# A change to a kernel

A Trainium2 kernel in raw Bass. Each change is traced through the code before it is run; then its result is given, and at the end why.

## The inputs

From the reference program:

~~~python
D_MODEL = 1024
BATCH = 1
SEQ = 256
DEPTH = 4
HEAD_DIM = 128
N_HEADS = D_MODEL // HEAD_DIM
N_DIFF_HEADS = D_MODEL // (2 * HEAD_DIM)
D_FF = 2816
ROPE_THETA = 500000.0
ROT_DIM = HEAD_DIM // 4
Q_BLOCK = 128
N_MIXERS = 3
EPS = 1e-6
NEG = -1e30
SB_NEG = -1e4
N_SB = (DEPTH + 2) // 3
N_DIFF = (DEPTH + 1) // 3
N_FOX = DEPTH // 3
kernel_name = "hybrid_sb_diff_fox_macaron"
F32 = jnp.float32
_drawn_inputs = setup_inputs
def setup_inputs(seed: int = 0) -> dict:
    key = jax.random.key(seed)
    ks = jax.random.split(key, 13)
    D, F = D_MODEL, D_FF
    x = jax.random.normal(ks[0], (BATCH, SEQ, D), F32)
    norm_g = 1.0 + 0.02 * jax.random.normal(ks[1], (DEPTH, 3, D), F32)
    final_g = 1.0 + 0.02 * jax.random.normal(ks[2], (D,), F32)
    ffn_w_gate = jax.random.normal(ks[3], (DEPTH, 2, D, F), F32) * D ** -0.5
    ffn_w_up = jax.random.normal(ks[4], (DEPTH, 2, D, F), F32) * D ** -0.5
    ffn_w_down = jax.random.normal(ks[5], (DEPTH, 2, F, D), F32) * F ** -0.5
    w_qkv = jax.random.normal(ks[6], (DEPTH, D, 3 * D), F32) * D ** -0.5
    w_o = jax.random.normal(ks[7], (DEPTH, D, D), F32) * D ** -0.5
    diff_lambda = 0.1 * jax.random.normal(ks[8], (N_DIFF, 4, HEAD_DIM), F32)
    diff_subln_g = 1.0 + 0.02 * jax.random.normal(ks[9], (N_DIFF, 2 * HEAD_DIM), F32)
    fox_w_f = jax.random.normal(ks[10], (N_FOX, D, N_HEADS), F32) * 0.5 * D ** -0.5
    fox_b_f = 2.0 + 0.1 * jax.random.normal(ks[11], (N_FOX, N_HEADS), F32)
    return {"x": x, "norm_g": norm_g, "final_g": final_g,
            "ffn_w_gate": ffn_w_gate, "ffn_w_up": ffn_w_up, "ffn_w_down": ffn_w_down,
            "w_qkv": w_qkv, "w_o": w_o,
            "diff_lambda": diff_lambda, "diff_subln_g": diff_subln_g,
            "fox_w_f": fox_w_f, "fox_b_f": fox_b_f}
def setup_inputs(seed=0):
    import zlib
    import numpy as np
    out = dict(_drawn_inputs(seed))
    spreads = {}
    factors = {'final_g': 7.805, 'diff_subln_g': 14.876, 'fox_b_f': 31.064, 'fox_w_f': 8.0}
    for name, (base, spread) in spreads.items():
        noise = np.random.default_rng([zlib.crc32(name.encode()), seed]).standard_normal(out[name].shape)
        drawn = base * np.exp(spread * noise) if base else spread * noise
        out[name] = __import__('jax').numpy.asarray(drawn.astype(out[name].dtype))
    for name, factor in factors.items():
        out[name] = (out[name] * factor).astype(out[name].dtype)
    return out
~~~

## The kernel

This version passes the check below. Parts that the changes do not touch are left out, as marked.

~~~python
import math
from contextlib import ExitStack
import numpy as np
import concourse.bass as bass
from concourse import mybir
F32 = mybir.dt.float32
F32R = mybir.dt.float32r
ALU = mybir.AluOpType
ACT = mybir.ActivationFunctionType
AX_X = mybir.AxisListType.X
P = 128
D, T, FF, DEPTH = 1024, 256, 2816, 4
HD = 128
DT = D // P
TB = T // P
COLS = 256
CHUNK = DT * COLS
HALF = CHUNK // 2
# ... lines 19 to 24 left out
PAIRS = D // COLS
# ... lines 26 to 43 left out
TRI = T + P
# ... lines 45 to 49 left out
C_ONES, C_IDENT, C_LATER, C_CUM = 0, 128, 256, 384
C_STRICT_T, C_CAUSAL, C_COS, C_SIN = 640, 1024, 1408, 1664
C_END = 1920
# ... lines 53 to 72 left out
def constants():
# ... lines 74 to 78 left out
    c[:, C_CUM:C_CUM + P] = a[:, None] <= a[None, :]
    c[:, C_CUM + P:C_CUM + 2 * P] = 1.0
# ... lines 81 to 92 left out
def phases():
    out, chunk, ffn = [], 0, 0
    for layer in range(DEPTH):
        for part in range(3):
            att = part == 1
            out.append((layer, 3 * layer + part, chunk, att, layer if att else ffn))
# ... lines 99 to 102 left out
def plan():
    uses, loads, users, places = [], [], [], {}
    for layer, n, c0, att, no in phases():
        order = ATT_ORDER if att else FFN_ORDER
        for w, (what, j) in enumerate(order, c0):
# ... lines 108 to 129 left out
def trunk(nc, stream, x_in, gains, consts, lam_in, subln_in, wf_in, bf_in, final_in, out):
    with ExitStack() as ctx:
        def sb(name, shape, dt=F32):
            return ctx.enter_context(nc.sbuf_tensor(name, shape, dt))
        def sem(name):
            return ctx.enter_context(nc.semaphore(name))
# ... lines 136 to 141 left out
        xn = sb("xn", [P, DT, 2, T], F32R)
        raw = sb("raw", [P, RAW, CHUNK])
        w_hi = sb("w_hi", [P, RING, CHUNK], F32R)
        w_lo = sb("w_lo", [P, RING, CHUNK], F32R)
        x = sb("x", [P, TB, D])
        with ExitStack() as extra_ctx:
            extra = extra_ctx.enter_context(nc.sbuf_tensor("extra", [P, 2, CHUNK], F32))
        xg = sb("xg", [P, 2, DT, T], F32R)
        m_hi = sb("m_hi", [P, 4, T], F32R)
        m_lo = sb("m_lo", [P, 4, T], F32R)
# ... lines 152 to 154 left out
        scratch = sb("scratch", [P, 4, 2 * TRI])
        wide = sb("wide", [P, DT, TRI])
        pair_h = sb("pair_h", [P, COLS])
        idle_in = pair_h[:, 0:P]
        with ExitStack() as cst_ctx:
            cst_r = cst_ctx.enter_context(nc.sbuf_tensor("cst_r", [P, C_END], F32R))
        cst = sb("cst", [P, C_END])
        gain = sb("gain", [P, NORMS, DT])
        r_row = sb("r_row", [P, T])
        sums = sb("sums", [P, 2, TB])
        final_gain = sb("final_gain", [P, D])
        mean = sb("mean", [P, TB])
        r_col = sb("r_col", [P, TB])
        half_neg = sb("half_neg", [P, TB])
        mean_apart = sb("mean_apart", [P, TB])
        r_apart = sb("r_apart", [P, TB])
        warm = sb("warm", [P, 1])
        row_max = sb("row_max", [P, 2, TB])
        neg_max = sb("neg_max", [P, 2, TB])
        row_sum = sb("row_sum", [P, 2, TB])
        row_inv = sb("row_inv", [P, 2, TB])
        lam_q = sb("lam_q", [P, 4])
        lam_p = sb("lam_p", [P, 2])
        lam_e = sb("lam_e", [P, 2])
        lam = sb("lam", [P, 2])
        subln = sb("subln", [P, 2])
        subln_s = sb("subln_s", [P, 2])
        wf = sb("wf", [P, DT, 8])
        wf_hi = sb("wf_hi", [P, DT, 8], F32R)
# ... lines 184 to 189 stand in the diff
        raw_loaded = [sem(f"raw_loaded{i}") for i in range(RAW)]
        ones_loaded = sem("ones_loaded")
        ident_loaded, const_loaded, gain_loaded = sem("ident_loaded"), sem("const_loaded"), sem("gain_loaded")
        x_loaded = sem("x_loaded0"), sem("x_loaded1")
        hi_ready = sem("hi_ready")
        lo_ready = sem("lo_ready")
        top_used = sem("top_used")
        acc_ready = sem("acc_ready")
        x_updated = sem("x_updated")
        turned_psum, turned_ready = sem("turned_psum"), sem("turned_ready")
        xg_hi_ready, xg_ready = sem("xg_hi_ready"), sem("xg_ready")
        squares_ready = sem("squares_ready")
        mean_ready, r_col_ready = sem("mean_ready"), sem("r_col_ready")
        r_diag_ready, r_row_psum, r_row_ready = sem("r_diag_ready"), sem("r_row_psum"), sem("r_row_ready")
        gu_psum = sem("gu_psum")
        b22_loaded, form_ready = sem("b22_loaded"), sem("form_ready")
        token_sums_ready, token_hi_ready, token_lo_ready = (
            sem("token_sums_ready"), sem("token_hi_ready"), sem("token_lo_ready"))
        part_psum, part_copied, pair_sums_ready = sem("part_psum"), sem("part_copied"), sem("pair_sums_ready")
        pair_silu_ready, pair_h_ready = sem("pair_silu_ready"), sem("pair_h_ready")
        normed_ready, xn_hi_ready, xn_ready = sem("normed_ready"), sem("xn_hi_ready"), sem("xn_ready")
        gate_rest_ready, gate_ready, own_silu_ready = sem("gate_rest_ready"), sem("gate_ready"), sem("own_silu_ready")
        up_rest_ready, up_ready, own_h_ready = sem("up_rest_ready"), sem("up_ready"), sem("own_h_ready")
        silu_ready, h_ready, h_psum = sem("silu_ready"), sem("h_ready"), sem("h_psum")
        h_hi_ready, h_split = sem("h_hi_ready"), sem("h_split")
        down_used = sem("down_used")
        out_used = sem("out_used")
        v_psum, v_ready = sem("v_psum"), sem("v_ready")
        qk_psum, qk_ready = sem("qk_psum"), sem("qk_ready")
        rope_in = sem("rope_in")
        scores_psum = sem("scores_psum")
# ... lines 221 to 227 stand in the diff
        pv_psum = sem("pv_psum")
        raw_half_loaded, hi_half_ready, lo_half_ready = sem("raw_half_loaded"), sem("hi_half_ready"), sem("lo_half_ready")
        osq_ready, ovar_psum, ovar_ready, or_ready, on_ready = (
            sem("osq_ready"), sem("ovar_psum"), sem("ovar_ready"), sem("or_ready"), sem("on_ready"))
        mix_hi_ready, mix_ready = sem("mix_hi_ready"), sem("mix_ready")
# ... lines 233 to 240 stand in the diff
        y_ready, stored = sem("y_ready"), sem("stored")
        last_gained_ready, last_ready = sem("last_gained_ready"), sem("last_ready")
        ones = cst[:, C_ONES:C_ONES + P]
# ... lines 244 to 249 stand in the diff
        sin = cst[0:ROT, C_SIN:C_SIN + T]
        xg_hi, xg_lo = xg[:, 0], xg[:, 1]
        wide_flat = wide[:].rearrange("p a b -> p (a b)")
        squares = [wide_flat[:, (BANKS + i) * HALF_D:(BANKS + i + 1) * HALF_D] for i in range(2)]
        attn = work[:, 2:4, 0:TRI]
        last_gained = wide_flat[:, 0:HALF_D]
        s_a, s_b, s_c = (scratch[:, i, :].rearrange("p (h c) -> p h c", h=2) for i in range(3))
        s_c_lo, s_c_hi = (scratch_r[:, i, :].rearrange("p (h c) -> p h c", h=2) for i in (1, 3))
        head_out = scratch[:, 3, 0:2 * T]
        silu_sb = [scratch[:, 2, tb * COLS:(tb + 1) * COLS] for tb in range(TB)]
        xn_hi, xn_lo = xn[:, :, 0, :], xn[:, :, 1, :]
# ... lines 261 to 267 stand in the diff
        def raw_at(place):
            return raw[:, place, :] if place < RAW else extra[:, place - RAW, :]
        def token_sum(i):
            return wide_flat[:, i * HALF_D:(i + 1) * HALF_D]
        S1, S2, S3, S4 = 1, 0, 4, 2
        def token_hi(i):
            if i in (S1, S2):
                at = 0 if i == S1 else 2
                return scratch_r[:, at:at + 2, 2 * T:2 * TRI]
            at = 5 if i == S3 else 3
            return wide_r[:, at * HALF_D:(at + 1) * HALF_D]
        def token_part(i, k):
            at = 0 if i == S1 else 2 if i == S2 else 5 if i == S3 else 3
            if i in (S1, S2):
                hi = scratch_r[:, at + k // 2, 2 * T + k % 2 * P:2 * T + (k % 2 + 1) * P]
            else:
                hi = wide_r[:, at * HALF_D + k * P:at * HALF_D + (k + 1) * P]
            return hi, wide_r[:, i * HALF_D + k * P:i * HALF_D + (k + 1) * P]
        def proj(w, c):
            return w[:, c % RING, :].rearrange("p (k n) -> p k n", k=DT)
        def down(w, c):
# ... lines 289 to 295 left out
        def xg_part(part, bank):
            return part[:, bank // TB * FIRST_KS:(bank // TB + 1) * FIRST_KS, bank % TB * P:(bank % TB + 1) * P]
# ... lines 298 to 329 left out
        def _(sp):
            def load(i):
                place, free = LOADS[i][4:]
                if free is not None:
# ... lines 334 to 350 left out
            for i, bank in enumerate(banks_of(NORMS - 1)):
# ... lines 352 to 378 left out
        def _(act):
# ... lines 380 to 384 left out
            def hi(c):
# ... lines 386 to 391 left out
                nc.scalar.activation(w_hi[:, c % RING, :], raw_at(place), ACT.Copy).then_inc(hi_ready, 1)
            def first_hi(half):
                if half == 0:
                    act.wait_ge(raw_half_loaded, 16)
                    nc.scalar.activation(w_hi[:, 0, 0:HALF], raw[:, 0, 0:HALF], ACT.Copy).then_inc(hi_half_ready, 1)
                else:
                    act.wait_ge(raw_loaded[0], 16)
                    nc.scalar.activation(w_hi[:, 0, HALF:], raw[:, 0, HALF:], ACT.Copy).then_inc(hi_ready, 1)
# ... lines 400 to 404 left out
            def ffn(layer, n, c0, _, f):
                split_to(c0 + (4 if n else 3))
                def hidden_hi(s, bank):
                    u = f * UNITS + s
                    act.wait_ge(h_psum, f * len(HIDDEN) + HIDDEN.index(s) + 1)
                    nc.scalar.activation(m_hi[:, u % 2 * 2:u % 2 * 2 + 2, :], halves(bank), ACT.Copy).then_inc(h_hi_ready, 1)
                def normed_hi(bank):
                    act.wait_ge(normed_ready, BANKS * f + bank + 1)
                    nc.scalar.activation(xg_part(xn_hi, bank), turned_gained(bank), ACT.Copy).then_inc(xn_hi_ready, 1)
                def token_sums_hi():
                    for i, which in enumerate((S3, S1, S2, S4)):
                        act.wait_ge(token_sums_ready, BANKS * f + i + 1)
                        source = halves(token_sum(which)) if which in (S1, S2) else token_sum(which)
                        nc.scalar.activation(token_hi(which), source, ACT.Copy).then_inc(token_hi_ready, 1)
# ... lines 419 to 434 left out
                def own_step_of(s):
# ... lines 436 to 443 left out
                    nc.scalar.activation(gate_rest, own_bank(0)[:, :, T:2 * T], ACT.Copy).then_inc(gate_rest_ready, 1)
# ... lines 445 to 452 left out
                    nc.scalar.activation(up_rest, own_bank(1)[:, :, T:2 * T], ACT.Copy).then_inc(up_rest_ready, 1)
# ... lines 454 to 456 left out
                    nc.scalar.activation(m_hi[:, u % 2 * 2:u % 2 * 2 + 2, :], up_sb, ACT.Copy).then_inc(h_hi_ready, 1)
                    if after or ahead:
                        split_to(g + 7)
                def pair_step(s):
                    p, q = f * len(SEVEN) + SEVEN.index(s), c0 + FFN_ORDER.index(("b11", s))
                    def copied(part, bank, place):
                        act.wait_ge(part_psum, len(PARTS) * p + part)
                        nc.scalar.activation(place, work[:, bank, :], ACT.Copy).then_inc(part_copied, 1)
# ... lines 465 to 486 left out
                        pair_step(s)
                split_to(c0 + FFN_CHUNKS + 2)
            def attention(layer, n, c0, _, kind):
                first = layer * PAIRS
                kind = KINDS[layer]
                def values(j):
                    split_to(c0 + ATT_ORDER.index(("v", j)) + 3)
                    act.wait_ge(v_psum, first + j + 1)
                    if j == 0:
                        act.wait_ge(r_col_ready, n + 1)
                    half, tb = j // TB, j % TB
                    nc.scalar.activation(v[:, tb, half * HALF_D:(half + 1) * HALF_D], work[:, V_BANK[j], :],
                                         ACT.Identity, scale=r_col[:, tb:tb + 1]).then_inc(v_ready, 1)
                act.preload_act_table_set("natural_log_exp_and_others")
                values(0)
                values(1)
                if layer == 0:
                    act.wait_ge(lam_psum, 1)
                    nc.scalar.activation(lam_e[:], work[:, 3, 0:2], ACT.Exp).then_inc(lam_exp, 1)
                if layer == 0:
# ... lines 507 to 512 stand in the diff
                    own_step()
                    nc.scalar.activation(fg[:, 1], fg[:, 1], ACT.Exp, scale=-1.0).then_inc(act_step, 1)
                    own_step()
                    nc.scalar.activation(fg[:, 2], fg[:, 1], ACT.Ln, bias=1.0).then_inc(f_ln, 1)
                values(2)
                values(3)
                def weights(b):
                    if kind == STICK:
                        act.wait_ge(logw_ready, KINDS[:layer].count(STICK) * PAIRS + b - first + 1)
                        nc.scalar.activation(w_t[:], s_b, ACT.Exp).then_inc(w_ready, 1)
                    else:
                        maps = 1 if kind == DIFF else 2
                        act.wait_ge(mixed_psum, b + 1)
                        nc.scalar.activation(w_t[:, 0:maps], attn[:, 0:maps], ACT.Copy).then_inc(w_ready, 1)
                def mix(b):
                    act.wait_ge(pv_psum, b + 1)
                    slot = 2 * (b % 2)
                    if kind != DIFF:
                        nc.scalar.activation(m_hi[:, slot:slot + 2, :], halves(work[:, 0, :]),
                                             ACT.Copy).then_inc(mix_hi_ready, 1)
                        return
                    if b == first + PAIRS - 1:
# ... lines 535 to 539 left out
                        nc.scalar.activation(scratch[:, 2, 0:2 * T], work[:, 0, :], ACT.Square).then_inc(osq_ready, 1)
                        return
                    nc.scalar.activation(head_out, work[:, 0, :], ACT.Copy)
                    nc.scalar.activation(scratch[:, 2, 0:2 * T], work[:, 0, :], ACT.Square).then_inc(osq_ready, 1)
                def sub_norm(b):
                    act.wait_ge(ovar_ready, b - first + 1)
                    nc.scalar.activation(scratch[:, 2, 0:T], scratch[:, 2, 0:T], ACT.Ln).then_inc(act_step, 1)
                    own_step()
                    nc.scalar.activation(scratch[:, 2, 0:T], scratch[:, 2, 0:T], ACT.Exp, scale=-0.5).then_inc(or_ready, 1)
# ... lines 549 to 555 left out
                def exponentials(a):
                    act.wait_ge(scores_ready, a + 1)
                    if kind == STICK:
# ... lines 559 to 563 left out
                        act.wait_ge(stick_ready, KINDS[:layer].count(STICK) * PAIRS + a - first + 1)
                        nc.scalar.activation(s_c_hi, s_c, ACT.Copy).then_inc(stick_hi_ready, 1)
                    else:
                        for h in range(2):
                            for tb, cols in enumerate(ROWS):
# ... lines 569 to 597 left out
            def gained_hi(n, bank):
                act.wait_ge(turned_ready, BANKS * n + bank + 1)
                nc.scalar.activation(xg_part(xg_hi, bank), turned_gained(bank), ACT.Copy).then_inc(xg_hi_ready, 1)
# ... lines 601 to 628 left out
            for half in range(2):
                part = slice(half * HALF, (half + 1) * HALF)
                act.dma_start(raw[:, 0, part], stream[0, :, part]).then_inc(raw_loaded[0] if half else raw_half_loaded, 16)
# ... lines 632 to 638 left out
        def _(dve):
            split = [0]
            own = [0]
            def done(ins):
                own[0] += 1
                ins.then_inc(dve_step, 1)
                dve.wait_ge(dve_step, own[0])
            def lo(c):
                place = USES[c][3]
                dve.wait_ge(hi_ready, c + 1)
                nc.vector.tensor_tensor(w_lo[:, c % RING, :], raw_at(place), w_hi[:, c % RING, :].bitcast(F32),
                                        ALU.subtract).then_inc(lo_ready, 1)
            def form(what, q):
                no, j = USES[q][1:3]
                p = no * len(SEVEN) + SEVEN.index(j)
                place = {part: USES[q + PAIR_ORDER.index(part)][3] for part in PAIR_ORDER}
                b11, b12, b21, b22 = (raw_at(place[part]) for part in ("b11", "t3", "b21", "b22"))
                if what == "t1":
# ... lines 657 to 659 left out
                    ins = nc.vector.tensor_tensor(raw_at(SUMS), b12, b11, ALU.subtract)
                elif what == "t3":
                    dve.wait_ge(b22_loaded, 16 * (p + 1))
                    ins = nc.vector.tensor_tensor(b12, b22, b12, ALU.subtract)
# ... lines 664 to 667 left out
                else:
                    dve.wait_ge(lo_ready, q + PAIR_ORDER.index("t2") + 1)
                    ins = nc.vector.tensor_tensor(raw_at(SUMS), b21, raw_at(SUMS), ALU.subtract)
                ins.then_inc(form_ready, 1)
            def first_lo(half):
                if half == 0:
                    dve.wait_ge(hi_half_ready, 1)
                    nc.vector.tensor_tensor(w_lo[:, 0, 0:HALF], raw[:, 0, 0:HALF], w_hi[:, 0, 0:HALF].bitcast(F32),
                                            ALU.subtract).then_inc(lo_half_ready, 1)
                else:
                    dve.wait_ge(hi_ready, 1)
                    nc.vector.tensor_tensor(w_lo[:, 0, HALF:], raw[:, 0, HALF:], w_hi[:, 0, HALF:].bitcast(F32),
                                            ALU.subtract).then_inc(lo_ready, 1)
# ... lines 681 to 689 left out
            def norm_diag(n):
                dve.wait_ge(r_col_ready, n + 1)
                for tb in range(TB):
                    ins = nc.vector.tensor_scalar(r_diag[:, tb * P:(tb + 1) * P], ident, r_col[:, tb:tb + 1], None,
                                                  ALU.mult)
# ... lines 695 to 698 left out
            def ffn(layer, n, c0, _, f):
# ... lines 700 to 704 left out
                def hidden_lo(s, bank):
                    u = f * UNITS + s
                    dve.wait_ge(h_hi_ready, u + 1)
                    nc.vector.tensor_tensor(m_lo[:, u % 2 * 2:u % 2 * 2 + 2, :], halves(bank),
                                            m_hi[:, u % 2 * 2:u % 2 * 2 + 2, :].bitcast(F32),
                                            ALU.subtract).then_inc(h_split, 1)
                def normed(bank):
                    row = r_row[:, bank % TB * P:(bank % TB + 1) * P]
                    nc.vector.tensor_tensor(turned_gained(bank), turned_gained(bank),
                                            row.unsqueeze(1).broadcast_to([P, FIRST_KS, P]),
                                            ALU.mult).then_inc(normed_ready, 1)
                def normed_lo(bank):
                    dve.wait_ge(xn_hi_ready, BANKS * f + bank + 1)
                    nc.vector.tensor_tensor(xg_part(xn_lo, bank), turned_gained(bank), xg_part(xn_hi, bank).bitcast(F32),
                                            ALU.subtract).then_inc(xn_ready, 1)
                def token_sums():
                    nc.vector.tensor_tensor(token_sum(S3), token_sum(0), token_sum(1), ALU.subtract).then_inc(token_sums_ready, 1)
                    nc.vector.tensor_tensor(token_sum(S1), token_sum(1), token_sum(3), ALU.add).then_inc(token_sums_ready, 1)
                    dve.wait_ge(token_sums_ready, BANKS * f + 2)
                    nc.vector.tensor_tensor(token_sum(S2), token_sum(S1), token_sum(0), ALU.subtract).then_inc(token_sums_ready, 1)
                    dve.wait_ge(token_sums_ready, BANKS * f + 3)
                    nc.vector.tensor_tensor(token_sum(S4), token_sum(2), token_sum(S2), ALU.subtract).then_inc(token_sums_ready, 1)
                def token_sums_lo():
                    for i, which in enumerate((S3, S1, S2, S4)):
# ... lines 729 to 732 left out
                        nc.vector.tensor_tensor(low, value, high.bitcast(F32), ALU.subtract).then_inc(token_lo_ready, 1)
                def turned_step(s):
# ... lines 735 to 747 left out
                    for tb in range(TB):
                        dve.wait_ge(silu_ready, (f * TURNED + s) * TB + tb + 1)
                        nc.vector.scalar_tensor_tensor(out=h_sb[s][tb], in0=unit_bank(s, tb)[:, COLS:2 * COLS],
                                                       scalar=r_col[:, tb:tb + 1], in1=silu_sb[tb], op0=ALU.mult,
                                                       op1=ALU.mult).then_inc(h_ready, 1)
# ... lines 753 to 755 left out
                def own_step_of(s):
# ... lines 757 to 777 left out
                    nc.vector.tensor_tensor(up_sb, up_sb, gate_sb, ALU.mult).then_inc(own_h_ready, 1)
# ... lines 779 to 781 left out
                    nc.vector.tensor_tensor(m_lo[:, u % 2 * 2:u % 2 * 2 + 2, :], up_sb,
                                            m_hi[:, u % 2 * 2:u % 2 * 2 + 2, :].bitcast(F32),
                                            ALU.subtract).then_inc(h_split, 1)
# ... lines 785 to 791 left out
                def pair_step(s):
                    p, q = f * len(SEVEN) + SEVEN.index(s), c0 + FFN_ORDER.index(("b11", s))
                    def part(i):
# ... lines 795 to 797 left out
                    def hidden_of(i, place):
                        dve.wait_ge(pair_silu_ready, 4 * p + i)
                        nc.vector.tensor_tensor(place[:, 0:COLS], place[:, 0:COLS], place[:, COLS:2 * COLS],
                                                ALU.mult).then_inc(pair_h_ready, 1)
                    dve.wait_ge(part_copied, 2 * p + 1)
                    part(3)
# ... lines 804 to 806 left out
                    nc.vector.tensor_tensor(pair_h[:], work[:, 0, COLS:2 * COLS], pair_h[:], ALU.mult).then_inc(pair_h_ready, 1)
                    part(5)
# ... lines 809 to 815 left out
                    part(6)
                    summed(first_part, work[:, 1, :], first_part)
                    hidden_of(3, first_part)
                    part(7)
# ... lines 820 to 832 left out
            def attention(layer, n, c0, _, kind):
# ... lines 834 to 841 left out
                norm_row(n)
                split_to(c0 + 4)
                if layer == 0:
                    lp = lam_q[:].rearrange("p (a b) -> p a b", b=2)
                    nc.vector.tensor_tensor(lam_p[:], lp[:, :, 0], lp[:, :, 1], ALU.mult).then_inc(lam_in_ready, 1)
                if layer == 0:
                    dve.wait_ge(wf_hi_ready, 1)
                    nc.vector.tensor_tensor(wf_lo[:], wf[:], wf_hi[:].bitcast(F32), ALU.subtract).then_inc(wf_ready, 1)
                if kind == DIFF:
                    nc.vector.tensor_scalar(subln_s[:], subln[:], 1.0 - LAM_INIT, None, ALU.mult)
                    dve.wait_ge(lam_exp, 1)
                    done(nc.vector.tensor_tensor(lam[:, 0:1], lam_e[:, 0:1], lam_e[:, 1:2], ALU.subtract))
                    done(nc.vector.tensor_scalar(lam[:, 1:2], lam[:, 0:1], LAM_INIT, None, ALU.add))
                if kind == FOX:
                    dve.wait_ge(f_psum, 1)
                    for tb in range(TB):
                        ins = nc.vector.scalar_tensor_tensor(
                            out=fg[:, 0, tb, :], in0=work[:, 1, tb * 8:(tb + 1) * 8], scalar=r_col[:, tb:tb + 1],
                            in1=bf[:], op0=ALU.mult, op1=ALU.add)
                    ins.then_inc(f_ready, 1)
                    dve.wait_ge(f_ln, 1)
# ... lines 863 to 877 stand in the diff
                        for h in range(2):
                            bank = work[:, 1 if pair % 2 else 3, h * T:(h + 1) * T]
                            head = 2 * pair + h
                            nc.vector.tensor_tensor(wide[:, head, 0:P], causal[:, 0:P], bank[:, 0:P], ALU.subtract)
                            ins = nc.vector.tensor_tensor(wide[:, head, P:TRI], causal[:, P:TRI], bank, ALU.subtract)
                        ins.then_inc(bias_ready, 1)
                    dve.wait_ge(bias_ready, PAIRS)
                def scale_qk(dst, bank, count, scale):
                    dve.wait_ge(qk_psum, count)
                    nc.vector.scalar_tensor_tensor(out=dst[:], in0=halves(work[:, bank, :]), scalar=scale,
                                                   in1=both(r_row[:]), op0=ALU.mult,
                                                   op1=ALU.mult).then_inc(rope_in if kind == DIFF else qk_ready, 1)
                def rotate(dst, k):
                    turned = wide[0:ROT, 0:2, 0:T]
                    dve.wait_ge(rope_in, k)
                    done(nc.vector.stream_shuffle(turned, dst[0:ROT], HALVES_SWAPPED))
                    nc.vector.tensor_tensor(dst[0:ROT], dst[0:ROT], both(cos), ALU.mult)
                    done(nc.vector.tensor_tensor(turned, turned, both(sin), ALU.mult))
                    nc.vector.tensor_tensor(dst[0:ROT], dst[0:ROT], turned, ALU.add).then_inc(qk_ready, 1)
                def log_weights(b):
                    dve.wait_ge(mixed_psum, b + 1)
                    nc.vector.tensor_tensor(s_b, s_a, attn, ALU.subtract).then_inc(logw_ready, 1)
                def mix(b):
                    slot = 2 * (b % 2)
                    dve.wait_ge(mix_hi_ready, b + 1)
                    nc.vector.tensor_tensor(m_lo[:, slot:slot + 2, :], halves(work[:, 0, :]),
                                            m_hi[:, slot:slot + 2, :].bitcast(F32),
                                            ALU.subtract).then_inc(mix_ready, 1)
                def sub_norm_mean(b):
                    dve.wait_ge(ovar_psum, b - first + 1)
                    nc.vector.tensor_scalar(scratch[:, 2, 0:T], work[:, 3, 0:T], 1.0 / COLS, EPS, ALU.mult,
                                            ALU.add).then_inc(ovar_ready, 1)
                def sub_norm(b):
                    dve.wait_ge(or_ready, b - first + 1)
                    nc.vector.tensor_tensor(halves(head_out), halves(head_out), both(scratch[:, 2, 0:T]),
                                            ALU.mult).then_inc(on_ready, 1)
                def sub_norm_split(b):
                    slot = 2 * (b % 2)
                    dve.wait_ge(mix_hi_ready, b + 1)
                    for h in range(2):
                        ins = nc.vector.scalar_tensor_tensor(
                            out=m_lo[:, slot + h, :], in0=head_out[:, h * T:(h + 1) * T],
                            scalar=subln_s[:, h:h + 1], in1=m_hi[:, slot + h, :].bitcast(F32),
                            op0=ALU.mult, op1=ALU.subtract)
                    ins.then_inc(mix_ready, 1)
                def apart_split(b):
                    slot = 2 * (b % 2)
                    dve.wait_ge(mix_hi_ready, b + 1)
                    for h in range(2):
                        ins = nc.vector.scalar_tensor_tensor(
                            out=m_lo[:, slot + h, :], in0=work[:, 0, h * T:(h + 1) * T],
                            scalar=subln_s[:, h:h + 1], in1=m_hi[:, slot + h, :].bitcast(F32),
                            op0=ALU.mult, op1=ALU.subtract)
                    ins.then_inc(mix_ready, 1)
                def apart_mean():
                    dve.wait_ge(ovar_psum, PAIRS)
                    nc.vector.tensor_scalar(mean_apart[:], work[:, 3, 0:TB], 1.0 / COLS, EPS, ALU.mult,
# ... lines 935 to 941 left out
                def mask(a):
# ... lines 943 to 947 left out
                    if kind == DIFF:
                        done(nc.vector.tensor_tensor(s_a, attn, both(causal), ALU.add))
                    else:
                        for h in range(2):
                            for tb, cols in enumerate(ROWS):
                                ins = nc.vector.scalar_tensor_tensor(
                                    out=s_a[:, h, cols], in0=attn[:, h, cols], scalar=cum_col[:, tb, 2 * j + h:2 * j + h + 1],
                                    in1=wide[:, 2 * j + h, cols], op0=ALU.add, op1=ALU.add)
                        done(ins)
                    for tb, cols in enumerate(ROWS):
                        ins = nc.vector.tensor_reduce(row_max[:, :, tb], s_a[:, :, cols], AX_X, ALU.max)
                    done(ins)
                    nc.vector.tensor_scalar(neg_max[:], row_max[:], -1.0, None, ALU.mult).then_inc(scores_ready, 1)
                def normalise(a):
                    dve.wait_ge(exp_ready, a + 1)
                    if kind == STICK:
                        nc.vector.scalar_tensor_tensor(out=s_c, in0=s_a, scalar=0.0, in1=s_c, op0=ALU.max,
                                                       op1=ALU.add).then_inc(stick_ready, 1)
                        dve.wait_ge(stick_hi_ready, KINDS[:layer].count(STICK) * PAIRS + a - first + 1)
                        nc.vector.tensor_tensor(s_c_lo, s_c, s_c_hi.bitcast(F32), ALU.subtract).then_inc(mix_in, 1)
                        return
                    done(nc.vector.reciprocal(row_inv[:], row_sum[:]))
                    if kind == FOX:
                        for h in range(2):
                            for tb, cols in enumerate(ROWS):
                                ins = nc.vector.tensor_scalar(s_a[:, h, cols], s_b[:, h, cols],
                                                              row_inv[:, h, tb:tb + 1], None, ALU.mult)
                        ins.then_inc(mix_in, 1)
                        return
                    for tb, cols in enumerate(ROWS):
                        ins = nc.vector.tensor_scalar(s_a[:, 1, cols], s_b[:, 1, cols], row_inv[:, 1, tb:tb + 1],
                                                      lam[:, 1:2], ALU.mult, ALU.mult)
                    done(ins)
                    for tb, cols in enumerate(ROWS):
                        ins = nc.vector.scalar_tensor_tensor(
                            out=s_a[:, 0, cols], in0=s_b[:, 0, cols], scalar=row_inv[:, 0, tb:tb + 1],
                            in1=s_a[:, 1, cols], op0=ALU.mult, op1=ALU.subtract)
# ... lines 985 to 1039 left out
            def update(n, i, scale):
                bank = banks_of(n)[i]
                dve.wait_ge(acc_ready, BANKS * (n - 1) + i + 1)
                if n == 3 * KINDS.index(DIFF) + 2:
                    dve.wait_ge(r_apart_ready, 1)
                    dve.wait_ge(x_early, i + 1)
                    nc.vector.scalar_tensor_tensor(out=x_part(bank), in0=work[:, APART[i], :],
                                                   scalar=r_apart[:, bank % TB:bank % TB + 1], in1=x_part(bank),
                                                   op0=ALU.mult, op1=ALU.add).then_inc(x_updated, 1)
                    return
                nc.vector.scalar_tensor_tensor(out=x_part(bank), in0=acc[:, bank, :], scalar=scale, in1=x_part(bank),
                                               op0=ALU.mult, op1=ALU.add).then_inc(x_updated, 1)
            def gained(n, bank):
                by_row = gain[:, n, bank // TB * FIRST_KS:(bank // TB + 1) * FIRST_KS]
                dve.wait_ge(turned_psum, BANKS * n + bank + 1)
                nc.vector.tensor_tensor(turned_gained(bank), turned(bank),
                                        by_row.unsqueeze(2).broadcast_to([P, FIRST_KS, P]),
                                        ALU.mult).then_inc(turned_ready, 1)
            def gained_lo(n, bank):
                dve.wait_ge(xg_hi_ready, BANKS * n + bank + 1)
                nc.vector.tensor_tensor(xg_part(xg_lo, bank), turned_gained(bank), xg_part(xg_hi, bank).bitcast(F32),
                                        ALU.subtract).then_inc(xg_ready, 1)
# ... lines 1062 to 1104 left out
            def final_output(tb, half):
                dve.wait_ge(r_col_ready, NORMS + tb)
                part = x_part(TB * half + tb)
                nc.vector.scalar_tensor_tensor(out=part, in0=part, scalar=r_col[:, tb:tb + 1],
                                               in1=final_gain[:, half * HALF_D:(half + 1) * HALF_D],
                                               op0=ALU.mult, op1=ALU.mult).then_inc(y_ready, 1)
            def final_gained():
                dve.wait_ge(x_updated, BANKS * (NORMS - 1))
                nc.vector.tensor_tensor(last_gained, x_part(3), final_gain[:, HALF_D:], ALU.mult).then_inc(last_gained_ready, 1)
# ... lines 1114 to 1119 left out
        def _(pe):
            def product(dst, a_hi, a_lo, b_hi, b_lo, start, stop, skip=False):
                nc.tensor.matmul(dst, a_hi, b_hi, start=start, stop=False, skip_group_check=skip)
                nc.tensor.matmul(dst, a_hi, b_lo, start=False, stop=False, skip_group_check=skip)
                return nc.tensor.matmul(dst, a_lo, b_hi, start=False, stop=stop, skip_group_check=skip)
            def project(dst, c, col, between=None):
                for k in range(DT):
                    if between is not None and k == DT // 2:
                        between()
                    ins = product(dst, proj(w_hi, c)[:, k, col:col + P], proj(w_lo, c)[:, k, col:col + P],
                                  xg_hi[:, k, :], xg_lo[:, k, :], start=k == 0, stop=k == DT - 1)
                return ins
            def contract_bank(c, slot, bank, first, last, dst=None):
                dst = acc[:, bank, :] if dst is None else dst
                tokens = slice(bank % TB * P, (bank % TB + 1) * P)
                cols = slice(bank // TB * HALF_D, (bank // TB + 1) * HALF_D)
                for t in range(2):
                    ins = product(dst, m_hi[:, slot + t, tokens], m_lo[:, slot + t, tokens],
# ... lines 1138 to 1144 left out
            def contract_last(c, slot, n):
                for i, bank in enumerate(banks_of(n)):
# ... lines 1147 to 1157 left out
            def norm_row(n):
                pe.wait_ge(r_diag_ready, n + 1)
                nc.tensor.matmul(acc[:, 1, 0:T], ones, r_diag[:], start=True, stop=True).then_inc(r_row_psum, 1)
            def ffn(layer, n, c0, _, f):
# ... lines 1162 to 1222 left out
                def own_gate_up(pair, c):
                    for t in range(2):
                        bank, cols = work[:, 2 * pair + t, :], slice(t * P, (t + 1) * P)
                        for k in range(DT):
                            hi, lo = proj(w_hi, c)[:, k, cols], proj(w_lo, c)[:, k, cols]
                            if k:
                                nc.tensor.matmul(bank[:, 0:T], lo, xn_hi[:, k, :], start=False, stop=False,
                                                 skip_group_check=True)
                            ins = nc.tensor.matmul(bank, hi, xn[:, k].rearrange("p h t -> p (h t)"), start=k == 0, stop=k == DT - 1,
                                                   skip_group_check=True)
                            if k == 0:
                                nc.tensor.matmul(bank[:, 0:T], lo, xn_hi[:, k, :], start=False, stop=False,
                                                 skip_group_check=True)
# ... lines 1236 to 1240 left out
                def quarter(bank, part, c, first, last):
                    pe.wait_ge(lo_ready, c + 1)
                    for k in range(FIRST_KS):
                        a_hi, a_lo = part(k)
# ... lines 1245 to 1353 left out
            def attention(layer, n, c0, _, kind):
# ... lines 1355 to 1358 left out
                def values(js):
# ... lines 1360 to 1362 left out
                    for part in range(2):
                        c = c0 + ATT_ORDER.index(("v", 2 * half + part))
                        pe.wait_ge(lo_ready, c + 1)
                        for j in js:
                            tokens = slice(j % TB * P, (j % TB + 1) * P)
                            if half == 0:
                                pe.wait_ge(xg_ready, BANKS * n + TB * part + j + 1)
                            for k in range(part * FIRST_KS, (part + 1) * FIRST_KS):
                                ins = product(work[:, V_BANK[j], :], xg_hi[:, k, tokens], xg_lo[:, k, tokens],
                                              wide_chunk(w_hi, c)[:, k % FIRST_KS, :],
                                              wide_chunk(w_lo, c)[:, k % FIRST_KS, :], start=k == 0, stop=k == DT - 1)
                                if kind == FOX and half == 0:
                                    forget_logit(j, k)
                            if part:
                                ins.then_inc(v_psum, 1)
                            elif j == 0:
                                turn_part(n, 3)
                def lambda_sums():
                    pe.wait_ge(lam_in_ready, 1)
                    nc.tensor.matmul(work[:, 3, 0:2], ones, lam_p[:], start=True, stop=True).then_inc(lam_psum, 1)
                def forget_logit(tb, k):
                    tokens = slice(tb * P, (tb + 1) * P)
                    ins = product(work[:, 1, tb * 8:(tb + 1) * 8], xg_hi[:, k, tokens], xg_lo[:, k, tokens],
                                  wf_hi[:, k, :], wf_lo[:, k, :], start=k == 0, stop=k == DT - 1, skip=True)
                    if tb == TB - 1 and k == DT - 1:
                        ins.then_inc(f_psum, 1)
                def head_projection(c, bank, h, between=None):
                    pe.wait_ge(lo_ready, c + 1)
                    ins = project(work[:, bank, h * T:(h + 1) * T], c, h * P, between)
# ... lines 1392 to 1404 stand in the diff
                        if pair >= 2:
# ... lines 1406 to 1414 stand in the diff
                    for h in range(2):
                        if kind == DIFF and h and a > first:
                            pe.wait_ge(ovar_ready, a - first)
                        q, k, bank = q_t[:, h, :], k_t[:, h, :], work[:, 2 + h, :]
                        if kind == STICK:
                            nc.tensor.matmul(bank[:, 0:T], k[:, 0:P], q, start=True, stop=True)
                            ins = nc.tensor.matmul(bank[:, T:TRI], k[:, P:T], q[:, P:T], start=True, stop=True)
                        else:
                            nc.tensor.matmul(bank[:, 0:P], q[:, 0:P], k[:, 0:P], start=True, stop=True)
                            ins = nc.tensor.matmul(bank[:, P:TRI], q[:, P:T], k, start=True, stop=True)
                    ins.then_inc(scores_psum, 1)
                def mixed(b):
                    if b == 0:
                        pe.wait_ge(later_ready, 1)
                    pe.wait_ge(mix_in, b + 1)
                    for h in range(1 if kind == DIFF else 2):
                        bank = work[:, 2 + h, :]
                        if kind == STICK:
                            nc.tensor.matmul(bank[:, 0:TRI], later, s_c_hi[:, h, :], start=True, stop=False,
                                             skip_group_check=True)
                            nc.tensor.matmul(bank[:, 0:TRI], later, s_c_lo[:, h, :], start=False, stop=True,
                                             skip_group_check=True)
                            ins = nc.tensor.matmul(bank[:, P:T], ones, s_c[:, h, T:TRI], start=False, stop=True,
                                                   skip_group_check=True)
# ... lines 1439 to 1442 left out
                def weighted_values(b):
                    pe.wait_ge(w_ready, b + 1)
                    for h in range(2):
# ... lines 1446 to 1448 left out
                        ins = nc.tensor.matmul(bank[:, P:T], v[:, 1, cols], w[:, T:TRI], start=False, stop=True,
                                               skip_group_check=True)
                    ins.then_inc(pv_psum, 1)
                def output_squares(j):
                    pe.wait_ge(osq_ready, j)
                    nc.tensor.matmul(work[:, 3, 0:T], ones, scratch[:, 2, 0:T], start=True, stop=False)
                    nc.tensor.matmul(work[:, 3, 0:T], ones, scratch[:, 2, T:2 * T], start=False,
# ... lines 1456 to 1472 left out
                def apart_squares():
                    pe.wait_ge(osq_ready, PAIRS)
                    for tb in range(TB):
                        for h in range(2):
                            at = h * T + tb * P
                            ins = nc.tensor.matmul(work[:, 3, tb:tb + 1], scratch[:, 2, at:at + P], ones[:, 0:1],
# ... lines 1479 to 1494 left out
                for j in range(PAIRS):
# ... lines 1496 to 1509 left out
                    if kind == FOX and j == 1:
                        pe.wait_ge(bias_ready, PAIRS)
# ... lines 1512 to 1523 left out
                    if j == 0:
# ... lines 1525 to 1529 left out
                        if kind == FOX:
                            forget_bias((2, 3))
                            pe.wait_ge(bias_ready, 3)
# ... lines 1533 to 1570 left out
def kernel(x, norm_g, final_g, ffn_w_gate, ffn_w_up, ffn_w_down, w_qkv, w_o,
# ... lines 1572 to 1584 left out
    for what, layer, part, j, _, _ in LOADS:
        if part == 1:
# ... lines 1587 to 1591 left out
        g, u_, d = (w[layer, part // 2] for w in (gate, up, down_w))
# ... lines 1593 to 1600 left out
    for c, chunk in enumerate(chunks):
# ... lines 1602 to 1604 left out
    arrays = {
# ... lines 1606 to 1612 left out
        "bf": np.ascontiguousarray(np.broadcast_to(np.asarray(fox_b_f)[0], (P, 8))),
        "final_gain": np.ascontiguousarray(np.broadcast_to(np.asarray(final_g), (P, D))),
# ... lines 1615 to 1621 left out
~~~

## The check

Each version is built for the chip and then run in the instruction-level simulator with its race detector on. The run must end, and the outputs must be finite and agree with the reference within bounds. A version can fail by a data race, a semaphore race, a deadlock, NaN or inf, wrong values, a read of memory that it has not written, or a refusal by the build. The simulator fills memory that was never written with NaN and refuses most reads of bytes that still belong to an earlier tile.

## Change 1, to the kernel above

~~~diff
--- before.py
+++ after.py
@@ -184,6 +184,8 @@
         wf_lo = sb("wf_lo", [P, DT, 8], F32R)
         bf = sb("bf", [P, 8])
         fg = sb("fg", [P, 4, TB, 8])
+        fg_hi = sb("fg_hi", [P, TB, 8], F32R)
+        fg_lo = sb("fg_lo", [P, TB, 8], F32R)
         cum_col = sb("cum_col", [P, TB, 8])
         acc = ctx.enter_context(nc.psum_tensor("acc", [P, 4, 512], F32))
         work = ctx.enter_context(nc.psum_tensor("work", [P, 4, 512], F32))
@@ -221,7 +223,7 @@
         scores_ready = sem("scores_ready")
         exp_ready = sem("exp_ready")
         mix_in = sem("mix_in")
-        later_ready, stick_ready, stick_hi_ready = sem("later_ready"), sem("stick_ready"), sem("stick_hi_ready")
+        later_ready, cum_ready, stick_ready, stick_hi_ready = sem("later_ready"), sem("cum_ready"), sem("stick_ready"), sem("stick_hi_ready")
         mixed_psum = sem("mixed_psum")
         logw_ready = sem("logw_ready")
         w_ready = sem("w_ready")
@@ -233,8 +235,8 @@
         lam_in_ready, lam_psum, lam_exp, lam_ready = sem("lam_prod"), sem("lam_psum"), sem("lam_exp"), sem("lam_ready")
         wf_hi_ready, wf_ready = sem("wf_hi_ready"), sem("wf_ready")
         f_psum, f_ready, f_ln, logf_ready = sem("f_psum"), sem("f_ready"), sem("f_ln"), sem("logf_ready")
-        cum_psum, lf_wide_ready, bias_psum, bias_ready = (
-            sem("cum_psum"), sem("lf_wide_ready"), sem("bias_psum"), sem("bias_ready"))
+        cum_psum, logf_split, cum_col_ready, bias_psum, bias_ready = (
+            sem("cum_psum"), sem("logf_split"), sem("cum_col_ready"), sem("bias_psum"), sem("bias_ready"))
         const_ready, idle_ready = sem("const_ready"), sem("idle_ready")
         dve_step, act_step = sem("dve_step"), sem("act_step")
         acc_early, x_early, r_apart_ready = sem("acc_early"), sem("x_early"), sem("r_apart_ready")
@@ -244,6 +246,7 @@
         ident = cst[:, C_IDENT:C_IDENT + P]
         later = cst_r[:, C_LATER:C_LATER + P]
         cum = cst[:, C_CUM:C_CUM + 2 * P]
+        cum_r = cst_r[:, C_CUM:C_CUM + 2 * P]
         strict_t = cst[:, C_STRICT_T:C_STRICT_T + TRI]
         causal = cst[:, C_CAUSAL:C_CAUSAL + TRI]
         cos = cst[0:ROT, C_COS:C_COS + T]
@@ -261,7 +264,6 @@
         gate_rest, up_rest, gate_sb, up_sb = (scratch[:, i, 0:2 * T].rearrange("p (h t) -> p h t", h=2) for i in range(4))
         first_part, second_part, first_sum, second_sum = (scratch[:, i, 0:2 * T] for i in range(4))
         h_sb = [[scratch[:, i, tb * COLS:(tb + 1) * COLS] for tb in range(TB)] for i in range(2)]
-        lf_wide = scratch[:].rearrange("p a b -> p (a b)")[:, 0:8 * T].rearrange("p (h b n) -> p h b n", h=8, b=TB)
         both = lambda a: a.unsqueeze(1).broadcast_to([a.shape[0], 2, a.shape[1]])
         flat = lambda a: a.rearrange("p a b -> p (a b)")
         halves = lambda ap: ap.rearrange("p (h t) -> p h t", h=2)
@@ -507,6 +509,7 @@
                     act.wait_ge(const_loaded, 16 * CONSTS)
                     nc.scalar.activation(wf_hi[:], wf[:], ACT.Copy).then_inc(wf_hi_ready, 1)
                     nc.scalar.activation(later, cst[:, C_LATER:C_LATER + P], ACT.Copy).then_inc(later_ready, 1)
+                    nc.scalar.activation(cum_r, cum, ACT.Copy).then_inc(cum_ready, 1)
                 if kind == FOX:
                     act.wait_ge(f_ready, 1)
                     nc.scalar.activation(fg[:, 1], fg[:, 0], ACT.Abs).then_inc(act_step, 1)
@@ -863,15 +866,13 @@
                     nc.vector.scalar_tensor_tensor(out=flat(fg[:, 3]), in0=flat(fg[:, 0]), scalar=0.0,
                                                    in1=flat(fg[:, 2]), op0=ALU.min,
                                                    op1=ALU.subtract).then_inc(logf_ready, 1)
+                    dve.wait_ge(logf_ready, 1)
+                    done(nc.vector.tensor_copy(fg_hi[:], fg[:, 3]))
+                    nc.vector.tensor_tensor(fg_lo[:], fg[:, 3], fg_hi[:].bitcast(F32), ALU.subtract).then_inc(logf_split, 1)
                 dve.wait_ge(r_row_ready, n + 1)
                 def forget_cums():
                     dve.wait_ge(cum_psum, 1)
-                    nc.vector.tensor_copy(flat(cum_col[:]), work[:, 3, 0:2 * 8])
-                    for head in range(2 * PAIRS):
-                        for tb in range(TB):
-                            ins = nc.vector.tensor_scalar(lf_wide[:, head, tb, :], ones, fg[:, 3, tb, head:head + 1],
-                                                          None, ALU.mult)
-                    ins.then_inc(lf_wide_ready, 1)
+                    nc.vector.tensor_copy(flat(cum_col[:]), work[:, 3, 0:2 * 8]).then_inc(cum_col_ready, 1)
                 def forget_bias():
                     for pair in range(PAIRS):
                         dve.wait_ge(bias_psum, pair + 1)
@@ -1392,13 +1393,16 @@
                     if h:
                         ins.then_inc(qk_psum, 1)
                 def forget_cums():
+                    pe.wait_ge(cum_ready, 1)
                     pe.wait_ge(logf_ready, 1)
-                    nc.tensor.matmul(work[:, 3, 0:8], cum[:, 0:P], fg[:, 3, 0, :], start=True, stop=True)
+                    nc.tensor.matmul(work[:, 3, 0:8], cum_r[:, 0:P].bitcast(F32), fg[:, 3, 0, :], start=True, stop=True)
                     nc.tensor.matmul(work[:, 3, 8:16], ones, fg[:, 3, 0, :], start=True, stop=False)
-                    nc.tensor.matmul(work[:, 3, 8:16], cum[:, 0:P], fg[:, 3, 1, :], start=False,
+                    nc.tensor.matmul(work[:, 3, 8:16], cum_r[:, 0:P].bitcast(F32), fg[:, 3, 1, :], start=False,
                                      stop=True).then_inc(cum_psum, 1)
                 def forget_bias(pairs):
-                    pe.wait_ge(lf_wide_ready, 1)
+                    pe.wait_ge(cum_ready, 1)
+                    pe.wait_ge(logf_split, 1)
+                    pe.wait_ge(cum_col_ready, 1)
                     for pair in pairs:
                         if pair == 1:
                             pe.wait_ge(qk_ready, 2 * first + 2)
@@ -1406,9 +1410,11 @@
                             pe.wait_ge(bias_ready, pair - 1)
                         for h in range(2):
                             bank, head = work[:, 1 if pair % 2 else 3, h * T:(h + 1) * T], 2 * pair + h
-                            nc.tensor.matmul(bank, lf_wide[:, head, 0, :], cum, start=True, stop=True)
-                            ins = nc.tensor.matmul(bank[:, P:T], lf_wide[:, head, 1, :], cum[:, 0:P], start=False,
-                                                   stop=True, skip_group_check=True)
+                            for tb, dst in enumerate((bank, bank[:, P:T])):
+                                for part in (fg_hi, fg_lo):
+                                    wide_one = part[:, tb, head:head + 1].broadcast_to([P, P])
+                                    ins = nc.tensor.matmul(dst, wide_one, cum_r[:, 0:T - tb * P], start=not tb and part is fg_hi,
+                                                           stop=tb == 1 and part is fg_lo, skip_group_check=True)
                         ins.then_inc(bias_psum, 1)
                 def scores(a):
                     pe.wait_ge(qk_ready, 2 * a + 2)
~~~

### Trace

1. The diff, hunk by hunk.
 - SBUF: `fg_hi` and `fg_lo` are added, [128, 2, 8] F32R, 64 bytes per partition each.
 - Semaphores: `cum_ready`, `logf_split` and `cum_col_ready` come in, `lf_wide_ready` goes.
 - View `cum_r`: `cst_r` columns 384 to 640.
 - View `lf_wide` over `scratch` is removed.
 - ACT, layer 0: a copy `cum` to `cum_r`, incrementing `cum_ready`.
 - DVE, FOX: a wait on `logf_ready`, a copy `fg[:, 3]` to `fg_hi`, a subtract into `fg_lo`, incrementing `logf_split`. `forget_cums` keeps only the `cum_col` copy and drops 16 wide products.
 - PE: `forget_cums` reads `cum_r` bitcast to F32. `forget_bias` does four F32R matmuls per head in banks `work` 1 and 3, in place of two F32 ones.

2. Names and counts. Does any printed line still use `lf_wide` or `lf_wide_ready`? The definition, the DVE producer loop, the PE wait and the two PE matmuls of `forget_bias` all go in the diff, and no other printed line names them. Semaphores grow by two; the Trainium skill's overview gives 256 per NeuronCore, and the printed declarations stay well below that. SBUF grows by 128 bytes; `RAW` and `RING` are in omitted lines, so no total can be formed.

3. What bytes are `cum_r`? `cst_r` is entered in `cst_ctx`, which closes before `cst = sb("cst", [P, C_END])`. The freed range has the same size, 1920 words, and `cst` takes it next, so the two are views of the same bytes. The line `later = cst_r[:, C_LATER:C_LATER + P]`, filled from `cst[:, C_LATER:...]`, has the same meaning. The new copy writes columns 384 to 640 in place. `C_STRICT_T` is 640 and `C_LATER + P` is 384, so it touches neither neighbour. Source and destination have equal address and width, so each element is written where it was read. The values are 0 and 1 (`a[:, None] <= a[None, :]` and `1.0`), which any rounding to F32R keeps.

4. Is that copy ordered after the load? ACT runs `act.wait_ge(const_loaded, 16 * CONSTS)` two instructions before it, the full count of the constant loads; `wf` and `later` rely on that wait too. The DMA that carries columns 384 to 640 is in omitted lines. Who else touches these columns while ACT rewrites them? The printed readers of `cum` are the PE lines of `forget_cums` and `forget_bias`, both in layer 2 (FOX), and both now begin with `pe.wait_ge(cum_ready, 1)`. DVE reads `ident`, `cos`, `sin` and `causal`, all outside the range. The write is made once, at layer 0, and `cum_ready` goes from 0 to 1 and stays.

5. DVE split. `logf_ready` is incremented by the `scalar_tensor_tensor` that writes `fg[:, 3]`. The next DVE instruction reads `fg[:, 3]`, a same-engine read after write, which the skill's Vector engine page says needs a semaphore. `dve.wait_ge(logf_ready, 1)` stands between them. The copy into `fg_hi` goes through `done`, which increments `dve_step` and waits for `own[0]`; the counter is kept at build time, so one more call shifts all later values together. The subtract reads `fg_hi` after that wait. Shapes: `fg[:, 3]` is [128, 2, 8], equal to both destinations. FOX is one layer of four (`DEPTH // 3` = 1), so each semaphore gets exactly one increment and each wait asks for 1.

6. Could an ambiguous increment satisfy a wait? `logf_ready` has one increment and now two waiting engines, PE and DVE, neither clearing it. `logf_split` and `cum_col_ready` have one DVE source each. No wait can be met by the wrong increment.

7. PE `forget_cums`. It writes `work[:, 3, 0:8]` with start and stop, then columns 8 to 16 as `ones` times block 0 (start) and the triangle times block 1 (stop). Both operands are F32 after the bitcast. The second start clears bits for the bank but not the data of columns 0 to 8, and that group is finished. Values match the earlier version, as `cum_r` holds the same 0 and 1.

8. Bank 3 reuse. `forget_bias` starts with pair 0, whose bank is `1 if pair % 2 else 3`, so bank 3. DVE must have read columns 0 to 16 first. The old order came from `lf_wide_ready`, on an instruction after the copy. Now the copy carries `.then_inc(cum_col_ready, 1)` itself, and PE does `pe.wait_ge(cum_col_ready, 1)` before any bias matmul. The collision rule of the PSUM page is met, since the increment fires on completion. Pair 1 uses bank 1 behind the unchanged `qk_ready, 2 * first + 2`. Pairs 2 and 3 keep `bias_ready, pair - 1`: pair 2 waits for 1, the DVE read of bank 3 for pair 0; pair 3 waits for 2.

9. Did the removed block protect `cum_col` for DVE itself? `mask` reads `cum_col[:, tb, ...]` as a pointer scalar. Between copy and reader stand eight wide subtractions and `dve.wait_ge(bias_ready, PAIRS)`, whose increments come from later instructions of the strict FIFO. Removing the `scratch` writes takes away accesses and adds none there.

10. Bias matmuls by hand, head h = 0 of pair 0. `bank` is columns 0 to 256.
 - tb = 0, hi: start = True, dst 256 columns, moving `cum_r[:, 0:256]`.
 - tb = 0, lo: start False, adds over the same 256.
 - tb = 1, hi: dst columns 128 to 256, moving `cum_r[:, 0:128]`, adds.
 - tb = 1, lo: same, stop = True.

 For h = 1 the bank slice is 256 to 512; its start clears bits over the whole 2 KiB bank, but h = 0 is complete and is only read afterwards. For pair 3, head 7, indices `head:head+1` reach 7:8, inside 8. The last matmul carries `bias_psum`, and PE matmuls complete in program order, so pair + 1 is right.

11. Is the stationary operand legal? `part[:, tb, head:head + 1]` is [128, 1], broadcast to [128, 128] with step 0. Partition dim 0 still steps one row, and later dims are element steps; a repeated source element breaks no stated rule. The fast-weight-load range from -1,023 to 1,024 elements includes 0. The Trainium skill does not say more for F32R weights with step 0; this is the least settled operand. Both matmul operands are F32R, written by ACT or DVE as F32R. Dst shapes 256 and 128 match the moving counts and stay in one bank.

12. Numbers. The result is the sum over s of (hi + lo)[s, head] times cum[s, t], the same sum as before, alike for all output rows. The split is the one used for `wf` and weights. With `fox_b_f` multiplied by 31.064 the gate bias is near 62 and the logit spread near 4, so log sigmoid is practically 0 in either form. Even if the DVE copy kept extra low bits, nothing measurable would change.

13. Can anything wait in a circle? DVE gives `logf_ready` and `logf_split` before waiting on `cum_psum`; PE gives `cum_psum` after `logf_ready` and the old `cum_ready`; DVE then gives `cum_col_ready`; PE runs the bias. No link points back.

14. Weighing. No access is found unordered, and no count disagrees. The riskiest new access is the PE write of bank 3 after the `cum_col` copy, closed by `pe.wait_ge(cum_col_ready, 1)`. The remaining doubt is whether the builder accepts the step-0 F32R stationary operand, about which nothing printed objects. The forecast is a pass.

Verdict before the run: it passes the check (chance of passing: 87 in 100).

### Result

The version passed the check. It also gave the right result on a Trainium2 chip.

## Why change 1 passed

A near version read memory that it had not written, or went out of bounds:

~~~text
RuntimeError: Attempt to read data for sbuf tensor cst (id: 26) accessed memory that's potentially conflicting with
  - cst_r (line 160, 
~~~

From that version to this one:

~~~diff
--- before.py
+++ after.py
@@ -1394,8 +1394,9 @@
                         ins.then_inc(qk_psum, 1)
                 def forget_cums():
+                    pe.wait_ge(cum_ready, 1)
                     pe.wait_ge(logf_ready, 1)
-                    nc.tensor.matmul(work[:, 3, 0:8], cum[:, 0:P], fg[:, 3, 0, :], start=True, stop=True)
+                    nc.tensor.matmul(work[:, 3, 0:8], cum_r[:, 0:P].bitcast(F32), fg[:, 3, 0, :], start=True, stop=True)
                     nc.tensor.matmul(work[:, 3, 8:16], ones, fg[:, 3, 0, :], start=True, stop=False)
-                    nc.tensor.matmul(work[:, 3, 8:16], cum[:, 0:P], fg[:, 3, 1, :], start=False,
+                    nc.tensor.matmul(work[:, 3, 8:16], cum_r[:, 0:P].bitcast(F32), fg[:, 3, 1, :], start=False,
                                      stop=True).then_inc(cum_psum, 1)
                 def forget_bias(pairs):
~~~

The rule is inferred from the message and the repair: the simulator refuses most reads, under the name of another tensor over the same bytes, of bytes last written under one tensor's name. `cst_r` is released before `cst = sb("cst", [P, C_END])`, so the two share memory. The new ACT copy `nc.scalar.activation(cum_r, cum, ACT.Copy)` hands the `C_CUM` columns to `cst_r` at layer 0.

The near version's `forget_cums` on PE still read `cum[:, 0:P]`, a slice of `cst`, in the FOX layer. Its run stopped with a read of `cst` conflicting with `cst_r`. The message names the two tensors but not the reading instruction; likely it is the first matmul of `forget_cums`, since its two matmuls with `cum` are the only readers that the differing lines change.

This version reads `cum_r[:, 0:P].bitcast(F32)`, which keeps the operand type and names the owner. It also adds `pe.wait_ge(cum_ready, 1)`, which orders PE after the copy. The near version lacked both, and its message speaks only of the name; no run of a version with only one of the two is shown. `forget_bias` reads the same columns through `cum_r` after its own `cum_ready` wait.

On the chip the bytes are 0 and 1 under either name, so the near fault is likely only the checker's; no chip run of the near version is shown. This version gave the right result on the chip.

The trace in hindsight. The forecast was right, but the deciding point was only half reached. Step 3 found the shared bytes and step 4 the `cum_ready` waits; step 7 took the `cum_r` bitcast as a matter of equal values and never said that a read through `cst` would be refused.

Step 4 is false in "two instructions before it": the wait is three before, with the `wf_hi` and `later` copies between. Step 9 is false in "eight wide subtractions": 4 pairs, 2 heads and 2 instructions each make 16. Step 13 is false in "the old `cum_ready`": this change adds that semaphore and the wait on it, as step 1 says; the conclusion that nothing waits in a circle stands.

Step 3 rested partly on a guess about how the freed range is reused; the message confirms that `cst` and `cst_r` conflict. The pass settles step 11's doubt: the step-0 F32R stationary operand builds, and the chip result was right.

To carry over. When a change rewrites part of a buffer in place through a second tensor name over the same bytes, check that every later reader of those columns, including ones outside the new code path, uses the new name until they are written again under the old one, and is ordered after the write.
